# A change to a kernel

A Trainium2 kernel in raw Bass. Each change is traced through the code before it is run; then its result is given, and at the end why.

## The inputs

From the reference program:

~~~python
D_MODEL = 1024
BATCH = 1
SEQ = 256
DEPTH = 2
HEAD_DIM = 64
N_RET_HEADS = 8
N_MOBA_HEADS = 8
RET_WIDTH = N_RET_HEADS * HEAD_DIM
MOBA_WIDTH = N_MOBA_HEADS * HEAD_DIM
RET_CHUNK = 128
MOBA_BLOCK = 256
MOBA_TOPK = 3
MOBA_Q_BLOCK = 64
GMLP_CHUNK = 128
GMLP_GROUPS = 8
GMLP_WIDTH = 2 * D_MODEL
FFN_HIDDEN = 4 * D_MODEL
ROPE_THETA = 10000.0
LN_EPS = 1e-5
N_EVEN = (DEPTH + 1) // 2
N_ODD = DEPTH // 2
DEEPNORM_ALPHA = (2 * DEPTH) ** 0.25
DEEPNORM_BETA = (8 * DEPTH) ** -0.25
IN_COLS = 4 * RET_WIDTH + 3 * MOBA_WIDTH
IN_SPLITS = [RET_WIDTH * i for i in range(1, 5)] + [4 * RET_WIDTH + MOBA_WIDTH * i for i in range(1, 3)]
kernel_name = "retnet_moba_gmlp_deepnorm_hybrid"
_drawn_inputs = setup_inputs
def setup_inputs(seed: int = 0) -> dict:
    key = jax.random.key(seed)
    ks = jax.random.split(key, 18)
    f32 = jnp.float32
    nrm = lambda k, shape, scale: jax.random.normal(k, shape, f32) * scale
    x = jax.random.normal(ks[0], (BATCH, SEQ, D_MODEL), f32)
    offset = jax.random.randint(ks[1], (BATCH, 1), 0, 4096, dtype=jnp.int32)
    positions = offset + jnp.arange(SEQ, dtype=jnp.int32)[None, :]
    return {
        "x": x,
        "positions": positions,
        "ln_gain": 1.0 + nrm(ks[2], (DEPTH, 2, D_MODEL), 0.02),
        "ln_bias": nrm(ks[3], (DEPTH, 2, D_MODEL), 0.02),
        "mix_w_in": nrm(ks[4], (N_EVEN, D_MODEL, IN_COLS), D_MODEL ** -0.5),
        "ret_gn_gain": 1.0 + nrm(ks[5], (N_EVEN, RET_WIDTH), 0.02),
        "mix_w_out": nrm(ks[6], (N_EVEN, RET_WIDTH + MOBA_WIDTH, D_MODEL), (RET_WIDTH + MOBA_WIDTH) ** -0.5 * DEEPNORM_BETA),
        "gmlp_w_uv": nrm(ks[7], (N_ODD, D_MODEL, 2 * GMLP_WIDTH), D_MODEL ** -0.5),
        "gmlp_b_uv": nrm(ks[8], (N_ODD, 2 * GMLP_WIDTH), 0.02),
        "gmlp_ln_gain": 1.0 + nrm(ks[9], (N_ODD, GMLP_WIDTH), 0.02),
        "gmlp_ln_bias": nrm(ks[10], (N_ODD, GMLP_WIDTH), 0.02),
        "gmlp_w_s": nrm(ks[11], (N_ODD, GMLP_GROUPS, GMLP_CHUNK, GMLP_CHUNK), GMLP_CHUNK ** -0.5),
        "gmlp_b_s": 1.0 + nrm(ks[12], (N_ODD, GMLP_GROUPS, GMLP_CHUNK), 0.02),
        "gmlp_w_out": nrm(ks[13], (N_ODD, GMLP_WIDTH, D_MODEL), GMLP_WIDTH ** -0.5 * DEEPNORM_BETA),
        "ffn_w_in": nrm(ks[14], (DEPTH, D_MODEL, FFN_HIDDEN), D_MODEL ** -0.5),
        "ffn_w_out": nrm(ks[15], (DEPTH, FFN_HIDDEN, D_MODEL), FFN_HIDDEN ** -0.5 * DEEPNORM_BETA),
    }
def setup_inputs(seed=0):
    import zlib
    import numpy as np
    out = dict(_drawn_inputs(seed))
    spreads = {}
    factors = {'ret_gn_gain': 23.74,
     'gmlp_b_uv': 8.0,
     'gmlp_ln_gain': 43.006,
     'gmlp_ln_bias': 46.394,
     'gmlp_b_s': 31.0}
    for name, (base, spread) in spreads.items():
        noise = np.random.default_rng([zlib.crc32(name.encode()), seed]).standard_normal(out[name].shape)
        drawn = base * np.exp(spread * noise) if base else spread * noise
        out[name] = __import__('jax').numpy.asarray(drawn.astype(out[name].dtype))
    for name, factor in factors.items():
        out[name] = (out[name] * factor).astype(out[name].dtype)
    return out
~~~

## The kernel

This version passes the check below. Parts that the changes do not touch are left out, as marked.

~~~python
from contextlib import ExitStack
import numpy as np
import concourse.bass as bass
from concourse import mybir
F32 = mybir.dt.float32
F32R = mybir.dt.float32r
I32 = mybir.dt.int32
ALU = mybir.AluOpType
ACT = mybir.ActivationFunctionType
AX_X = mybir.AxisListType.X
P = 128
SEQ = 256
NT = SEQ // P
D = 1024
KD = D // P
HALF_D = D // 2
HEADS = 8
HD = 64
HEAD_PAIRS = HEADS // 2
ROPE_HALF = HD // 2
RW = HEADS * HD
GROUPS = 8
GW = 2048
GM = GW // P
FF = 4096
FM = FF // P
EPS = 1e-5
ALPHA = float((2 * 2) ** 0.25)
QK_SCALE = float(HD) ** -0.5
MASKED = -3.0e38
LNS = 4
PIECES = 4
PW = D // PIECES
EVENTS = NT * PIECES
IN_ORDER = [(t, q) for q in range(PIECES) for t in range(NT)]
LN_ORDER = [(0, 0), (0, 1), (1, 0), (1, 1), (0, 2), (1, 2), (0, 3), (1, 3)]
OUT_ORDER = [(t, q) for t in range(NT) for q in range(PIECES)]
def pieces_in(order, q):
    return 1 + max(order.index((t, p)) for t in range(NT) for p in range(q + 1))
UNIT = 2048
HALF = UNIT // 2
SLOTS = 4
LOOK = 6
N_PROJ, N_OUT, N_FF, N_GV, N_GU, N_GO = 14, 4, 16, 8, 8, 8
U_PROJ = 0
U_OUT = U_PROJ + N_PROJ
U_FA = U_OUT + N_OUT
U_FB = U_FA + N_FF
U_GV = U_FB + N_FF
U_GU = U_GV + N_GV
U_GO = U_GU + N_GU
U_FC = U_GO + N_GO
U_FD = U_FC + N_FF
UNITS = U_FD + N_FF
QB, KB, VB, QA, KA, VA, GA = range(7)
GROUP_COLUMN = [4 * RW, 5 * RW, 6 * RW, 0, RW, 2 * RW, 3 * RW]
ROTATED = (QB, KB, QA, KA)
# ... lines 58 to 71 left out
    def __init__(self, eng, sem):
        self.eng, self.sem, self.n = eng, sem, 0
    def inc(self, ins):
        ins.then_inc(self.sem, 1)
        self.n += 1
        return self.n
    def wait(self, n=None):
        self.eng.wait_ge(self.sem, self.n if n is None else n)
def build(nc, x, positions, ln_gain, ln_bias, mix_w_in, ret_gn_gain, mix_w_out, gmlp_w_uv,
# ... lines 81 to 83 left out
    with ctx:
        def sb(name, shape, dt=F32):
            return ctx.enter_context(nc.sbuf_tensor(name, shape, dt))
        def sem(name):
            return ctx.enter_context(nc.semaphore(name))
# ... lines 89 to 91 left out
        xt_high = sb("xt_high", [P, KD, SEQ], F32R)
        xt_low = sb("xt_low", [P, KD, SEQ], F32R)
        ht_high = sb("ht_high", [P, 4, SEQ], F32R)
        ht_low = sb("ht_low", [P, 4, SEQ], F32R)
        resid = sb("resid", [P, NT, D])
        work = sb("work", [P, NT, D])
        ident = sb("ident", [P, P])
        ones = sb("ones", [P, P])
# ... lines 100 to 115 left out
        causal = area(15360, 3 * P)
# ... lines 117 to 137 left out
        def cols(n):
            a = used_cols[0]
            used_cols[0] += n
            return small[:, a:a + n]
# ... lines 142 to 146 left out
        gn_stats = cols(6 * 2 * HEADS)
        gn_mv = cols(2 * 2 * HEADS)
        gn_rstd = cols(2 * HEADS)
        ln_stats = cols(6 * 2 * NT)
        ln_mv = cols(2 * NT)
        ln_rstd = cols(NT)
        v_stats = cols(6 * 4 * NT)
        v_mv = cols(2 * NT)
        v_rstd = cols(NT)
        half_pi = cols(1)
        ps_y = ctx.enter_context(nc.psum_tensor("ps_y", [P, 4, 512], F32))
        ps_m = ctx.enter_context(nc.psum_tensor("ps_m", [P, 4, 512], F32))
        raw_landed = [sem(f"raw_landed{i}") for i in range(2 * SLOTS)]
        w_high_ready = sem("w_high_ready")
        w_low_ready = sem("w_low_ready")
        w_used = sem("w_used")
# ... lines 163 to 176 left out
        ones_ready = sem("ones_ready")
        dve_step = sem("dve_step")
        half_pi_ready = sem("half_pi_ready")
# ... lines 180 to 184 left out
        xt_low_ready = sem("xt_low_ready")
# ... lines 186 to 202 left out
        gate_silu = sem("gate_silu")
# ... lines 204 to 210 left out
        y_done = sem("y_done")
        ln_var = sem("ln_var")
        ln_std = sem("ln_std")
        ln_done = sem("ln_done")
# ... lines 215 to 238 left out
        w2_v = [ffn_w_out[l].rearrange("(k p) n -> p k n", p=P) for l in range(2)]
        def wide(tile, slot):
            return tile[:, slot, :].rearrange("p (k n) -> p k n", k=4)
        def tall(tile, slot, half):
            return tile[:, slot, half * HALF:(half + 1) * HALF].rearrange("p (k c) -> p k c", k=KD)
        def flat(tile, slot, half):
            return tile[:, slot, half * HALF:(half + 1) * HALF]
        TURN_BANKS = [ps_m[:, 3, 0:PW]] + [ps_y[:, b, 0:PW] for b in range(4)]
        def piece_bank(e):
            return TURN_BANKS[e % len(TURN_BANKS)].rearrange("p (k c) -> p k c", k=2)
        def split_high(act, unit_base, j, i=0):
            u, h = unit_base + j // 2, j % 2
            half = 2 * unit_base + j
            act.wait_ge(raw_landed[half % (2 * SLOTS)], 16 * (u // SLOTS + 1 + i))
            if half >= 2 * SLOTS:
                act.wait_ge(w_used, half - 2 * SLOTS + 1 + 8 * i)
            nc.scalar.activation(flat(w_high, u % SLOTS, h), flat(raw, u % SLOTS, h),
                                 ACT.Copy).then_inc(w_high_ready, 1)
        def split_low(dve, unit_base, j, i=0):
            u, h = unit_base + j // 2, j % 2
            dve.wait_ge(w_high_ready, 2 * unit_base + j + 1 + 8 * i)
            nc.vector.tensor_tensor(flat(w_low, u % SLOTS, h), flat(raw, u % SLOTS, h),
                                    flat(w_high, u % SLOTS, h), ALU.subtract).then_inc(w_low_ready, 1)
        total_halves = 2 * UNITS
        def ahead(step, eng, unit_base, j, i=0):
            half = 2 * unit_base + j + LOOK
            if isinstance(i, int):
                half, i = half + 8 * i, 0
            if half < total_halves:
                step(eng, half // 2, half % 2, i)
        block = ctx.enter_context(nc.Block())
        @block.sync
        def _(sp):
# ... lines 272 to 278 left out
            def load_tall(view, unit_base, n):
                with sp.Fori(0, n // 4) as i:
                    for j in range(8):
                        load(2 * unit_base + j, i, view[:, :, bass.ds((8 * i + j) * P, P)])
            def load_rows(view, unit_base, n):
                with sp.Fori(0, n // 4) as i:
                    for j in range(8):
                        load(2 * unit_base + j, i, view[:, bass.ds(8 * i + j, 1), :])
# ... lines 287 to 336 left out
            for t in range(NT):
                for n in range(2):
                    sp.wait_ge(ln_done, EVENTS * (LNS - 1) + OUT_ORDER.index((t, 2 * n + 1)) + 1)
                    s = slice(n * HALF_D, (n + 1) * HALF_D)
                    sp.dma_start(out_v[:, t, s], resid[:, t, s]).then_inc(out_written[2 * t + n], 16)
            for s in out_written:
                sp.wait_ge(s, 16)
        @block.gpsimd
        def _(pool):
            step = Count(pool, pool_step)
            pool.dma_start(pos_i[:, :], positions.rearrange("a (t p) -> p (a t)", p=P),
                           allow_slow_non_contiguous=True) \
                .then_inc(rope_in_landed, 16)
            pool.dma_start(freq[:, :], inv_freq.partition_broadcast(P)).then_inc(freq_landed, 16)
            step.inc(nc.gpsimd.memset(ident[:, :], 0.0))
            step.inc(nc.gpsimd.memset(causal, 0.0))
            nc.gpsimd.memset(ones[:, :], 1.0).then_inc(ones_ready, 1)
            nc.gpsimd.memset(half_pi, float(np.pi / 2)).then_inc(half_pi_ready, 1)
            step.wait()
            nc.gpsimd.affine_select(out=ident[:, :], in_=ident[:, :], compare_op=ALU.not_equal,
                                    fill=1.0, base=0, pattern=[[-1, P]], channel_multiplier=1) \
# ... lines 358 to 362 left out
            def angle_part(n):
                w = NT * ROPE_HALF
                return work[:, 0, n * w:(n + 1) * w].rearrange("p (t f) -> p t f", t=NT)
# ... lines 366 to 424 left out
        def _(act):
            def ln_scalar(ln, t):
                act.wait_ge(ln_var, NT * ln + t + 1)
                nc.scalar.activation(ln_rstd[:, t:t + 1], ln_rstd[:, t:t + 1], ACT.Sqrt) \
                    .then_inc(ln_std, 1)
            def xt_piece(turned, e, order):
                t, q = order[e]
                act.wait_ge(xt_turned, turned + e + 1)
                nc.scalar.activation(xt_high[:, 2 * q:2 * q + 2, t * P:(t + 1) * P], piece_bank(e),
                                     ACT.Copy).then_inc(xt_high_ready, 1)
            def qk_out(g):
                for t in range(NT):
                    act.wait_ge(qk_turned, NT * ROTATED.index(g) + t + 1)
                    nc.scalar.activation(qk_t[g][:, :, t * P:(t + 1) * P],
                                         ps_m[:, 2 * (g % 2) + t, :].rearrange("p (k c) -> p k c", k=4),
                                         ACT.Copy).then_inc(qk_t_ready, 1)
            def v_out(g):
                act.wait_ge(w_used, 4 * (g + 1))
                for t in range(NT):
                    nc.scalar.activation(v_n[g][:, t, :], ps_m[:, 2 * (g % 2) + t, :],
                                         ACT.Copy).then_inc(v_ready, 1)
# ... lines 446 to 453 left out
            def p_out(h):
                act.wait_ge(p_turned, h + 1)
                nc.scalar.activation(p_moba[:, h, :], ps_y[:, h % 4, 0:3 * P], ACT.Copy) \
                    .then_inc(p_t_ready, 1)
# ... lines 458 to 498 left out
            for t in range(NT):
                nc.scalar.activation(gate[:, t, :], ps_m[:, 2 * (GA % 2) + t, :], ACT.Silu) \
                    .then_inc(gate_silu, 1)
            for j in range(2):
                ahead(split_high, act, U_OUT, j)
# ... lines 504 to 508 left out
            for j in range(2, 4):
                ahead(split_high, act, U_OUT, j)
            def tail(ln, unit_base):
                ahead(split_high, act, unit_base, 0)
                ln_scalar(ln, 0)
                if ln == LNS - 1:
                    ln_scalar(ln, 1)
                    return
                for e in range(EVENTS):
                    if LN_ORDER[e] == (1, 0):
                        ln_scalar(ln, 1)
                    xt_piece(EVENTS * (ln + 1), e, LN_ORDER)
                for j in range(1, 4):
                    ahead(split_high, act, unit_base, j)
            tail(0, U_OUT + 2)
            def tall_stage(unit_base, n, tile_base, finish, ready, after_first=None):
                def tile(i, j):
                    ahead(split_high, act, unit_base, j, i)
                    if isinstance(i, int) and 8 * i + j == 2 * n - 1:
                        for k in range(2):
                            hidden_high(k, ready, 2 * (unit_base + n))
                    act.wait_ge(w_used, 2 * unit_base + 8 * i + j + 1)
                    finish(i, j, ps_m[:, j % 4, 0:SEQ]).then_inc(act_out, 1)
                bodies = n // 4
                first = 0
                if after_first is not None:
                    for j in range(8):
                        tile(0, j)
                    after_first()
                    first = 1
                with act.Fori(first, bodies - 1) as i:
                    for j in range(8):
                        tile(i, j)
                for j in range(8):
                    tile(bodies - 1, j)
            def relu_tile(i, j, bank):
                return nc.scalar.activation(hidden[:, bass.ds(8 * i + j, 1), :].rearrange("p a b -> p (a b)"),
                                            bank, ACT.Relu)
# ... lines 547 to 552 left out
            def rows_stage(ln, unit_base, tiles, ready):
                loops = (tiles - 4) // 8
                if loops > 1:
                    with act.Fori(0, loops) as i:
                        for j in range(8):
                            ahead(split_high, act, unit_base, j, i)
                            hidden_high(j + 2, ready, 2 * unit_base, i)
                for n in range(8 * loops if loops > 1 else 0, tiles - 4):
                    ahead(split_high, act, unit_base, n)
                    hidden_high(n + 2, ready, 2 * unit_base)
                for n in range(tiles - 2, tiles):
                    hidden_high(n, ready, 2 * unit_base)
                tail(ln, unit_base + tiles // 2 - 2)
# ... lines 566 to 598 left out
        def _(dve):
            step = Count(dve, dve_step)
            def xt_piece(turned, e, order):
                t, q = order[e]
                dve.wait_ge(xt_high_ready, turned + e + 1)
                s = (slice(None), slice(2 * q, 2 * q + 2), slice(t * P, (t + 1) * P))
                nc.vector.tensor_tensor(xt_low[s], piece_bank(e), xt_high[s], ALU.subtract) \
                    .then_inc(xt_low_ready, 1)
            def rstd_of(var, out_cols):
                step.inc(nc.vector.tensor_scalar(out_cols, var, EPS, None, ALU.add))
                step.wait()
                return nc.vector.reciprocal(out_cols, out_cols)
            def add_resid(ln, t, n, end):
                if (t, n) == (1, 1):
                    dve.wait_ge(w_used, end)
                else:
                    dve.wait_ge(y_done, 3 * ln + 2 * t + n + 1)
                s = slice(n * HALF_D, (n + 1) * HALF_D)
                step.inc(nc.vector.scalar_tensor_tensor(
                    out=work[:, t, s], in0=resid[:, t, s], scalar=ALPHA, in1=ps_y[:, 2 * t + n, :],
                    op0=ALU.mult, op1=ALU.add))
                step.wait()
                c = 6 * (2 * t + n)
                step.inc(nc.vector.bn_stats(ln_stats[:, c:c + 6], work[:, t, s]))
            def variance(ln, t):
                step.wait()
                mv = ln_mv[:, 2 * t:2 * t + 2]
                step.inc(nc.vector.bn_aggr(mv, ln_stats[:, 12 * t:12 * t + 12]))
                step.wait()
                rstd_of(mv[:, 1:2], ln_rstd[:, t:t + 1]).then_inc(ln_var, 1)
            def centre(e, order):
                t, q = order[e]
                s = slice(q * PW, (q + 1) * PW)
                return step.inc(nc.vector.scalar_tensor_tensor(
                    out=work[:, t, s], in0=work[:, t, s], scalar=ln_mv[:, 2 * t:2 * t + 1],
                    in1=ln_tab[:, 0, s], op0=ALU.subtract, op1=ALU.mult))
            def scale(ln, e, order, centred):
                t, q = order[e]
                s = slice(q * PW, (q + 1) * PW)
                dve.wait_ge(ln_std, NT * ln + t + 1)
                step.wait(centred)
                nc.vector.scalar_tensor_tensor(out=resid[:, t, s], in0=work[:, t, s],
                                               scalar=ln_rstd[:, t:t + 1], in1=ln_tab[:, 1, s],
                                               op0=ALU.mult, op1=ALU.add).then_inc(ln_done, 1)
            def layer_norm(ln, end):
                last = ln == LNS - 1
                order = OUT_ORDER if last else LN_ORDER
                for n in range(2):
                    add_resid(ln, 0, n, end)
                variance(ln, 0)
                dve.wait_ge(tab_landed, 16 * (ln + 1))
                dve.wait_ge(tab2_landed, 16 * (ln + 1))
                first = order.index((1, 0))
                centred = [centre(0, order)]
                for e in range(first):
                    if e + 1 < first:
                        centred.append(centre(e + 1, order))
                    scale(ln, e, order, centred[e])
                add_resid(ln, 1, 0, end)
                if not last:
                    xt_piece(EVENTS * (ln + 1), 0, order)
                add_resid(ln, 1, 1, end)
                variance(ln, 1)
                centred.append(centre(first, order))
                for e in range(first, EVENTS):
                    if e > first and not last:
                        xt_piece(EVENTS * (ln + 1), e - 2, order)
                    if e + 1 < EVENTS:
                        centred.append(centre(e + 1, order))
                    scale(ln, e, order, centred[e])
                if not last:
                    for e in range(EVENTS - 2, EVENTS):
                        xt_piece(EVENTS * (ln + 1), e, order)
            for j, q in ((0, 0), (1, 1), (2, None), (3, 2), (4, 3), (5, None)):
                if q is not None:
                    for t in range(NT):
                        xt_piece(0, NT * q + t, IN_ORDER)
                split_low(dve, 0, j)
            def rope(g):
                dve.wait_ge(w_used, 4 * (g + 1))
                r = ROTATED.index(g)
                if r == 0:
                    dve.wait_ge(rope_tab_ready, 4)
                for t in range(NT):
                    if r > 0:
                        dve.wait_ge(rope_added, NT * (r - 1) + t + 1)
                    src = ps_m[:, 2 * (g % 2) + t, :].rearrange("p (h d) -> p h d", h=HEADS)
                    a = work[:, t, 0:RW].rearrange("p (h d) -> p h d", h=HEADS)
                    b = work[:, t, RW:2 * RW].rearrange("p (h d) -> p h d", h=HEADS)
                    wide_cos = cos2[:, t:t + 1, :].to_broadcast([P, HEADS, HD])
                    wide_sin = sin2[:, t:t + 1, :].to_broadcast([P, HEADS, HD])
                    nc.vector.tensor_tensor(a, src, wide_cos, ALU.mult).then_inc(rope_products, 1)
                    for to, of in ((slice(0, ROPE_HALF), slice(ROPE_HALF, HD)),
                                   (slice(ROPE_HALF, HD), slice(0, ROPE_HALF))):
                        nc.vector.tensor_tensor(b[:, :, to], src[:, :, of], wide_sin[:, :, to],
                                                ALU.mult).then_inc(rope_products, 1)
            def moba_mask(batch):
                if batch == 0:
                    dve.wait_ge(consts_ready, 2)
                for h in range(4 * batch, 4 * batch + 4):
                    dve.wait_ge(moba_scores, h + 1)
                    nc.vector.tensor_tensor(p_moba[:, h, :], ps_y[:, h % 4, 0:3 * P], causal,
                                            ALU.add).then_inc(moba_masked, 1)
                hs = slice(4 * batch, 4 * batch + 4)
                dve.wait_ge(moba_masked, 4 * batch + 4)
                for t, s in ((1, slice(0, 2 * P)), (0, slice(2 * P, 3 * P))):
                    step.inc(nc.vector.tensor_reduce(mx[:, t * HEADS:(t + 1) * HEADS][:, hs], p_moba[:, hs, s],
                                                     AX_X, ALU.max))
                step.wait()
                two = lambda c: c.rearrange("p (t h) -> p t h", t=2)[:, :, hs]
                nc.vector.tensor_scalar(two(neg_mx), two(mx), -QK_SCALE, None, ALU.mult).then_inc(moba_max, 1)
# ... lines 710 to 718 left out
            def per_head(c):
                return c.unsqueeze(2).to_broadcast([P, HEADS, HD])
# ... lines 721 to 752 left out
                    step.inc(nc.vector.tensor_tensor(y, y, per_head(gn_rstd[:, t * HEADS:(t + 1) * HEADS]),
                                                     ALU.mult))
                step.wait()
            for j in range(2 * N_PROJ):
                if j == 2:
                    rope(QB)
                ahead(split_low, dve, 0, j)
                if j in (8, 16, 20):
                    rope(j // 4 - 1)
                if j == 12:
                    moba_mask(0)
                if j == 14:
# ... lines 765 to 793 left out
            for j in range(2, 4):
                ahead(split_low, dve, U_OUT, j)
            def tail(ln, unit_base):
                ahead(split_low, dve, unit_base, 0)
                layer_norm(ln, 2 * unit_base + 4)
                for j in range(1, 4):
                    ahead(split_low, dve, unit_base, j)
            tail(0, U_OUT + 2)
            def tall_stage(unit_base, n):
                with dve.Fori(0, n // 4) as i:
                    for j in range(8):
                        ahead(split_low, dve, unit_base, j, i)
# ... lines 806 to 811 left out
            def rows_stage(ln, unit_base, tiles, seen, between=None):
                for n in range(2):
                    hidden_low(n, seen)
                loops = (tiles - 4) // 8
                if loops > 1:
                    with dve.Fori(0, loops) as i:
                        for j in range(8):
                            ahead(split_low, dve, unit_base, j, i)
                            hidden_low(j + 2, seen, i)
                if between is not None:
                    between()
                for n in range(8 * loops if loops > 1 else 0, tiles - 4):
                    ahead(split_low, dve, unit_base, n)
                    hidden_low(n + 2, seen)
                for n in range(tiles - 2, tiles):
                    hidden_low(n, seen)
                tail(ln, unit_base + tiles // 2 - 2)
# ... lines 829 to 863 left out
            def normalise(m):
                for t in range(NT):
                    nc.vector.tensor_scalar(vn_tile[:, m % 2, t, :], v_gate[:, t, m * P:(m + 1) * P],
                                            v_mv[:, 2 * t:2 * t + 1], v_rstd[:, t:t + 1],
                                            ALU.subtract, ALU.mult).then_inc(vn_ready, 1)
# ... lines 869 to 889 left out
        def _(pe):
            def turn(bank, src, n=4):
                for c in range(n):
                    last = nc.tensor.transpose(bank[:, c * P:(c + 1) * P], src[:, c * P:(c + 1) * P], ident[:, :])
                return last
            def turn_piece(turned, e, order):
                t, q = order[e]
                if e >= len(TURN_BANKS):
                    pe.wait_ge(xt_low_ready, turned + e - len(TURN_BANKS) + 1)
                turn(TURN_BANKS[e % len(TURN_BANKS)], resid[:, t, q * PW:(q + 1) * PW], 2) \
                    .then_inc(xt_turned, 1)
            def turn_ln(ln, e):
                pe.wait_ge(ln_done, EVENTS * ln + e + 1)
                turn_piece(EVENTS * (ln + 1), e, LN_ORDER)
            def wide_half(slot, quarter, banks):
                hi, lo = wide(w_high, slot), wide(w_low, slot)
                for k in (2 * quarter, 2 * quarter + 1):
                    k4 = k % 4
                    for t in range(NT):
                        s = slice(t * P, (t + 1) * P)
                        out_b = banks[t]
                        nc.tensor.matmul(out_b, xt_high[:, k, s], hi[:, k4, :], start=(k == 0), stop=False)
                        nc.tensor.matmul(out_b, xt_high[:, k, s], lo[:, k4, :], start=False, stop=False)
                        mm = nc.tensor.matmul(out_b, xt_low[:, k, s], hi[:, k4, :], start=False,
                                              stop=(k == KD - 1))
                return mm
            def turn_input(q):
                pe.wait_ge(x_landed[q], 16)
                for t in range(NT):
                    turn_piece(0, NT * q + t, IN_ORDER)
# ... lines 920 to 937 left out
            def scores_ret(pair):
                for h in (2 * pair, 2 * pair + 1):
                    rows = slice((h % 2) * HD, (h % 2 + 1) * HD)
                    if h >= 4:
                        pe.wait_ge(ret_decayed, h - 3)
                    q, k = qk_t[QA][rows, pair, :], qk_t[KA][rows, pair, :]
                    bank = ps_y[:, h % 4, :]
                    nc.tensor.matmul(bank[:, 0:2 * P], k[:, 0:P], q[:, 0:2 * P], start=True, stop=True)
                    nc.tensor.matmul(bank[:, 2 * P:3 * P], k[:, P:2 * P], q[:, P:2 * P], start=True, stop=True) \
                        .then_inc(ret_scores, 1)
# ... lines 948 to 965 left out
            def values_ret():
                pe.wait_ge(v_ready, 2 * NT)
                for h in range(HEADS):
                    pe.wait_ge(ret_decayed, h + 1)
                    c = slice(h * HD, (h + 1) * HD)
                    w = p_ret[:, h, :]
                    nc.tensor.matmul(ps_m[:, 2, c], w[:, 0:P], v_n[VA][:, 0, c], start=True, stop=True)
                    nc.tensor.matmul(ps_m[:, 3, c], w[:, P:2 * P], v_n[VA][:, 0, c], start=True, stop=False)
                    mm = nc.tensor.matmul(ps_m[:, 3, c], w[:, 2 * P:3 * P], v_n[VA][:, 1, c],
                                          start=False, stop=True)
                mm.then_inc(ret_out, 1)
            def turn_moba_output():
                for t in range(NT):
                    pe.wait_ge(y_moba_ready, t + 1)
                    turn(ps_y[:, t, :], y_moba[:, t, :]).then_inc(c_turned, 1)
# ... lines 981 to 1016 left out
                    scores_ret(3)
                if j == 25:
                    values_ret()
            def rows_products(stationary, t, n, slot, half, start, stop):
                (hi, lo) = stationary
                s = slice(t * P, (t + 1) * P)
                c = slice(n * HALF_D, (n + 1) * HALF_D)
                bank = ps_y[:, 2 * t + n, :]
                wh, wl = flat(w_high, slot, half)[:, c], flat(w_low, slot, half)[:, c]
                nc.tensor.matmul(bank, hi[:, s], wh, start=start, stop=False)
                nc.tensor.matmul(bank, hi[:, s], wl, start=False, stop=False)
                return nc.tensor.matmul(bank, lo[:, s], wh, start=False, stop=stop)
            def rows_half(unit_base, j, stationary, start):
                for t in range(NT):
                    for n in range(2):
                        mm = rows_products(stationary, t, n, (unit_base + j // 2) % SLOTS, j % 2, start, False)
                mm.then_inc(w_used, 1)
            def rows_tail(ln, unit_base, stationary, ready):
                for t in range(NT):
                    for n in range(2):
                        for j in range(4):
                            if t == 0 and n == 0:
                                pe.wait_ge(w_low_ready, 2 * unit_base + j + 1)
                                ready(j)
                            mm = rows_products(stationary(j), t, n, (unit_base + j // 2) % SLOTS, j % 2,
                                               False, j == 3)
                            if (t, n) == (1, 1):
                                mm.then_inc(w_used, 1)
                                if j == 1 and ln < LNS - 1:
                                    turn_ln(ln, 0)
                                    turn_ln(ln, 1)
                        if (t, n) != (1, 1):
                            mm.then_inc(y_done, 1)
            pe.wait_ge(ret_decayed, HEADS)
            for j in range(4):
                pe.wait_ge(w_low_ready, 2 * U_OUT + j + 1)
                rows_half(U_OUT, j, (ht_high[:, j, :], ht_low[:, j, :]), j == 0)
                if j == 1:
                    for t in range(NT):
                        pe.wait_ge(y_ret_ready, t + 1)
                        turn(ps_m[:, 2 + t, :], y_ret[:, t, :]).then_inc(c_turned, 1)
            pe.wait_ge(c_low_ready, 2 * NT)
            rows_tail(0, U_OUT + 2, lambda j: (xt_high[:, j, :], xt_low[:, j, :]), lambda j: None)
            def tall_products(slot, half, bank, ks=range(KD)):
                hi, lo = tall(w_high, slot, half), tall(w_low, slot, half)
                for k in ks:
# ... lines 1063 to 1066 left out
            def tall_stage(unit_base, n, tile_base, ln, after_first=None):
                def tile(i, j):
                    pe.wait_ge(w_low_ready, 2 * unit_base + 8 * i + j + 1)
                    if not (isinstance(i, int) and tile_base + 8 * i + j < 4):
                        pe.wait_ge(act_out, tile_base + 8 * i + j - 3)
                    tall_products((unit_base + j // 2) % SLOTS, j % 2, ps_m[:, j % 4, 0:SEQ]) \
                        .then_inc(w_used, 1)
                turn_between = {(0, 1): 4, (0, 2): 5, (1, 1): 6, (2, 0): 7}
                for e in (2, 3):
                    turn_ln(ln, e)
                pe.wait_ge(w_low_ready, 2 * unit_base + 3)
                for q in range(PIECES):
                    pe.wait_ge(xt_low_ready, EVENTS * (ln + 1) + pieces_in(LN_ORDER, q))
                    for j in range(3):
                        mm = tall_products((unit_base + j // 2) % SLOTS, j % 2, ps_m[:, j, 0:SEQ],
                                           (2 * q, 2 * q + 1))
                        if q == PIECES - 1:
                            mm.then_inc(w_used, 1)
                        if (q, j) in turn_between:
                            turn_ln(ln, turn_between[q, j])
                for j in range(3, 8):
                    tile(0, j)
                if after_first is not None:
                    after_first()
                with pe.Fori(1, n // 4) as i:
                    for j in range(8):
                        tile(i, j)
            def rows_stage(ln, unit_base, tiles, seen, between=None):
                def ready(j, i=0):
                    pe.wait_ge(ht_low_ready, seen + j + 1 + 8 * i)
                for j in range(4):
                    pe.wait_ge(w_low_ready, 2 * unit_base + j + 1)
                    ready(j)
                    rows_half(unit_base, j, (ht_high[:, j, :], ht_low[:, j, :]), j == 0)
                if between is not None:
                    between()
                loops = (tiles - 8) // 8
                if loops > 1:
                    with pe.Fori(0, loops) as i:
                        for j in range(4, 12):
                            pe.wait_ge(w_low_ready, 2 * unit_base + 8 * i + j + 1)
                            ready(j, i)
                            rows_half(unit_base, j, (ht_high[:, j % 4, :], ht_low[:, j % 4, :]), False)
                for j in range(4 + (8 * loops if loops > 1 else 0), tiles - 4):
                    pe.wait_ge(w_low_ready, 2 * unit_base + j + 1)
                    ready(j)
                    rows_half(unit_base, j, (ht_high[:, j % 4, :], ht_low[:, j % 4, :]), False)
                if between is not None:
                    pe.wait_ge(spatial_add_ready, GM)
                rows_tail(ln, unit_base + tiles // 2 - 2, lambda j: (ht_high[:, j, :], ht_low[:, j, :]),
                          lambda j: ready(tiles - 4 + j))
# ... lines 1118 to 1134 left out
            pe.wait_ge(act_out, FM)
            pe.wait_ge(ws_t_ready, 3)
            rows_stage(1, U_FB, FM, 0, row_sum_products)
            for e in (2, 3):
                turn_ln(1, e)
            for j in range(2 * N_GV):
                g, q = j // 4, j % 4
                if g == 0:
                    if q in (1, 2):
                        turn_ln(1, 2 + 2 * q)
                        turn_ln(1, 3 + 2 * q)
                    pe.wait_ge(xt_low_ready, 2 * EVENTS + pieces_in(LN_ORDER, q))
                if q == 0 and g >= 2:
                    pe.wait_ge(v_biased, NT * (g - 1))
                pe.wait_ge(w_low_ready, 2 * U_GV + j + 1)
                wide_half((U_GV + j // 2) % SLOTS, q, [ps_m[:, 2 * (g % 2) + t, :] for t in range(NT)]) \
                    .then_inc(w_used, 1)
            def mix_tile(m):
                pe.wait_ge(vn_ready, 2 * m + 2)
# ... lines 1154 to 1175 left out
_INS = ["x", "positions", "ln_gain", "ln_bias", "mix_w_in", "ret_gn_gain", "mix_w_out", "gmlp_w_uv",
# ... lines 1177 to 1184 left out
def kernel(**inputs):
# ... lines 1186 to 1190 left out
    args = [nc.dram_tensor(f"in_{name}", a.shape, mybir.dt.from_np(a.dtype), kind="ExternalInput").ap()
            for name, a in arrays.items()]
    args.append(nc.dram_tensor("out_0", (1, SEQ, D), F32, kind="ExternalOutput").ap())
# ... lines 1194 to 1197 left out
~~~

## The check

Each version is built for the chip and then run in the instruction-level simulator with its race detector on. The run must end, and the outputs must be finite and agree with the reference within bounds. A version can fail by a data race, a semaphore race, a deadlock, NaN or inf, wrong values, a read of memory that it has not written, or a refusal by the build. The simulator fills memory that was never written with NaN and refuses most reads of bytes that still belong to an earlier tile.

## Change 1, to the kernel above

~~~diff
--- before.py
+++ after.py
@@ -35,6 +35,9 @@
 IN_ORDER = [(t, q) for q in range(PIECES) for t in range(NT)]
 LN_ORDER = [(0, 0), (0, 1), (1, 0), (1, 1), (0, 2), (1, 2), (0, 3), (1, 3)]
 OUT_ORDER = [(t, q) for t in range(NT) for q in range(PIECES)]
+LN_ORDERS = [LN_ORDER, OUT_ORDER, LN_ORDER, OUT_ORDER]
+Y_BLOCKS = [(0, 0, 512), (0, 512, 512), (1, 0, 512), (1, 512, 256), (1, 768, 256)]
+LAST_BLOCK = len(Y_BLOCKS) - 1
 def pieces_in(order, q):
     return 1 + max(order.index((t, p)) for t in range(NT) for p in range(q + 1))
 UNIT = 2048
@@ -147,7 +150,7 @@
         gn_stats = cols(6 * 2 * HEADS)
         gn_mv = cols(2 * 2 * HEADS)
         gn_rstd = cols(2 * HEADS)
-        ln_stats = cols(6 * 2 * NT)
+        ln_stats = cols(6 * 4 * NT)
         ln_mv = cols(2 * NT)
         ln_rstd = cols(NT)
         v_stats = cols(6 * 4 * NT)
@@ -156,6 +159,8 @@
         half_pi = cols(1)
         ps_y = ctx.enter_context(nc.psum_tensor("ps_y", [P, 4, 512], F32))
         ps_m = ctx.enter_context(nc.psum_tensor("ps_m", [P, 4, 512], F32))
+        def y_bank(b):
+            return ps_m[:, 1, 0:Y_BLOCKS[b][2]] if b == LAST_BLOCK else ps_y[:, b, 0:Y_BLOCKS[b][2]]
         raw_landed = [sem(f"raw_landed{i}") for i in range(2 * SLOTS)]
         w_high_ready = sem("w_high_ready")
         w_low_ready = sem("w_low_ready")
@@ -344,14 +349,14 @@
         @block.gpsimd
         def _(pool):
             step = Count(pool, pool_step)
+            step.inc(nc.gpsimd.memset(ident[:, :], 0.0))
+            step.inc(nc.gpsimd.memset(causal, 0.0))
+            nc.gpsimd.memset(ones[:, :], 1.0).then_inc(ones_ready, 1)
+            nc.gpsimd.memset(half_pi, float(np.pi / 2)).then_inc(half_pi_ready, 1)
             pool.dma_start(pos_i[:, :], positions.rearrange("a (t p) -> p (a t)", p=P),
                            allow_slow_non_contiguous=True) \
                 .then_inc(rope_in_landed, 16)
             pool.dma_start(freq[:, :], inv_freq.partition_broadcast(P)).then_inc(freq_landed, 16)
-            step.inc(nc.gpsimd.memset(ident[:, :], 0.0))
-            step.inc(nc.gpsimd.memset(causal, 0.0))
-            nc.gpsimd.memset(ones[:, :], 1.0).then_inc(ones_ready, 1)
-            nc.gpsimd.memset(half_pi, float(np.pi / 2)).then_inc(half_pi_ready, 1)
             step.wait()
             nc.gpsimd.affine_select(out=ident[:, :], in_=ident[:, :], compare_op=ALU.not_equal,
                                     fill=1.0, base=0, pattern=[[-1, P]], channel_multiplier=1) \
@@ -515,9 +520,9 @@
                     ln_scalar(ln, 1)
                     return
                 for e in range(EVENTS):
-                    if LN_ORDER[e] == (1, 0):
+                    if LN_ORDERS[ln][e] == (1, 0):
                         ln_scalar(ln, 1)
-                    xt_piece(EVENTS * (ln + 1), e, LN_ORDER)
+                    xt_piece(EVENTS * (ln + 1), e, LN_ORDERS[ln])
                 for j in range(1, 4):
                     ahead(split_high, act, unit_base, j)
             tail(0, U_OUT + 2)
@@ -608,22 +613,24 @@
                 step.inc(nc.vector.tensor_scalar(out_cols, var, EPS, None, ALU.add))
                 step.wait()
                 return nc.vector.reciprocal(out_cols, out_cols)
-            def add_resid(ln, t, n, end):
-                if (t, n) == (1, 1):
+            def add_resid(ln, block, end):
+                if block == LAST_BLOCK:
                     dve.wait_ge(w_used, end)
                 else:
-                    dve.wait_ge(y_done, 3 * ln + 2 * t + n + 1)
-                s = slice(n * HALF_D, (n + 1) * HALF_D)
+                    dve.wait_ge(y_done, LAST_BLOCK * ln + block + 1)
+                t, start, width = Y_BLOCKS[block]
+                s = slice(start, start + width)
                 step.inc(nc.vector.scalar_tensor_tensor(
-                    out=work[:, t, s], in0=resid[:, t, s], scalar=ALPHA, in1=ps_y[:, 2 * t + n, :],
+                    out=work[:, t, s], in0=resid[:, t, s], scalar=ALPHA, in1=y_bank(block),
                     op0=ALU.mult, op1=ALU.add))
                 step.wait()
-                c = 6 * (2 * t + n)
-                step.inc(nc.vector.bn_stats(ln_stats[:, c:c + 6], work[:, t, s]))
+                for q in range(start // PW, (start + width) // PW):
+                    c = 6 * (4 * t + q)
+                    step.inc(nc.vector.bn_stats(ln_stats[:, c:c + 6], work[:, t, q * PW:(q + 1) * PW]))
             def variance(ln, t):
                 step.wait()
                 mv = ln_mv[:, 2 * t:2 * t + 2]
-                step.inc(nc.vector.bn_aggr(mv, ln_stats[:, 12 * t:12 * t + 12]))
+                step.inc(nc.vector.bn_aggr(mv, ln_stats[:, 24 * t:24 * t + 24]))
                 step.wait()
                 rstd_of(mv[:, 1:2], ln_rstd[:, t:t + 1]).then_inc(ln_var, 1)
             def centre(e, order):
@@ -641,34 +648,35 @@
                                                scalar=ln_rstd[:, t:t + 1], in1=ln_tab[:, 1, s],
                                                op0=ALU.mult, op1=ALU.add).then_inc(ln_done, 1)
             def layer_norm(ln, end):
-                last = ln == LNS - 1
-                order = OUT_ORDER if last else LN_ORDER
-                for n in range(2):
-                    add_resid(ln, 0, n, end)
+                order = LN_ORDERS[ln]
+                first = order.index((1, 0))
+                lows = [0]
+                def low_parts(upto):
+                    while lows[0] <= upto and ln < LNS - 1:
+                        xt_piece(EVENTS * (ln + 1), lows[0], order)
+                        lows[0] += 1
+                for block in (0, 1):
+                    add_resid(ln, block, end)
                 variance(ln, 0)
                 dve.wait_ge(tab_landed, 16 * (ln + 1))
                 dve.wait_ge(tab2_landed, 16 * (ln + 1))
-                first = order.index((1, 0))
                 centred = [centre(0, order)]
                 for e in range(first):
                     if e + 1 < first:
                         centred.append(centre(e + 1, order))
                     scale(ln, e, order, centred[e])
-                add_resid(ln, 1, 0, end)
-                if not last:
-                    xt_piece(EVENTS * (ln + 1), 0, order)
-                add_resid(ln, 1, 1, end)
+                add_resid(ln, 2, end)
+                low_parts(first // 2 - 1)
+                add_resid(ln, 3, end)
+                add_resid(ln, 4, end)
                 variance(ln, 1)
                 centred.append(centre(first, order))
                 for e in range(first, EVENTS):
-                    if e > first and not last:
-                        xt_piece(EVENTS * (ln + 1), e - 2, order)
+                    scale(ln, e, order, centred[e])
                     if e + 1 < EVENTS:
                         centred.append(centre(e + 1, order))
-                    scale(ln, e, order, centred[e])
-                if not last:
-                    for e in range(EVENTS - 2, EVENTS):
-                        xt_piece(EVENTS * (ln + 1), e, order)
+                    low_parts(e - 1)
+                low_parts(EVENTS - 1)
             for j, q in ((0, 0), (1, 1), (2, None), (3, 2), (4, 3), (5, None)):
                 if q is not None:
                     for t in range(NT):
@@ -753,12 +761,11 @@
                     step.inc(nc.vector.tensor_tensor(y, y, per_head(gn_rstd[:, t * HEADS:(t + 1) * HEADS]),
                                                      ALU.mult))
                 step.wait()
+            rope_at = {2: QB, 8: KB, 16: QA, 20: KA}
             for j in range(2 * N_PROJ):
-                if j == 2:
-                    rope(QB)
+                if j in rope_at:
+                    rope(rope_at[j])
                 ahead(split_low, dve, 0, j)
-                if j in (8, 16, 20):
-                    rope(j // 4 - 1)
                 if j == 12:
                     moba_mask(0)
                 if j == 14:
@@ -900,18 +907,20 @@
                     .then_inc(xt_turned, 1)
             def turn_ln(ln, e):
                 pe.wait_ge(ln_done, EVENTS * ln + e + 1)
-                turn_piece(EVENTS * (ln + 1), e, LN_ORDER)
-            def wide_half(slot, quarter, banks):
+                turn_piece(EVENTS * (ln + 1), e, LN_ORDERS[ln])
+            def wide_products(slot, quarter, t, bank):
                 hi, lo = wide(w_high, slot), wide(w_low, slot)
+                s = slice(t * P, (t + 1) * P)
                 for k in (2 * quarter, 2 * quarter + 1):
                     k4 = k % 4
-                    for t in range(NT):
-                        s = slice(t * P, (t + 1) * P)
-                        out_b = banks[t]
-                        nc.tensor.matmul(out_b, xt_high[:, k, s], hi[:, k4, :], start=(k == 0), stop=False)
-                        nc.tensor.matmul(out_b, xt_high[:, k, s], lo[:, k4, :], start=False, stop=False)
-                        mm = nc.tensor.matmul(out_b, xt_low[:, k, s], hi[:, k4, :], start=False,
-                                              stop=(k == KD - 1))
+                    nc.tensor.matmul(bank, xt_high[:, k, s], hi[:, k4, :], start=(k == 0), stop=False)
+                    nc.tensor.matmul(bank, xt_high[:, k, s], lo[:, k4, :], start=False, stop=False)
+                    mm = nc.tensor.matmul(bank, xt_low[:, k, s], hi[:, k4, :], start=False,
+                                          stop=(k == KD - 1))
+                return mm
+            def wide_half(slot, quarter, banks):
+                for t in range(NT):
+                    mm = wide_products(slot, quarter, t, banks[t])
                 return mm
             def turn_input(q):
                 pe.wait_ge(x_landed[q], 16)
@@ -1017,37 +1026,37 @@
                     scores_ret(3)
                 if j == 25:
                     values_ret()
-            def rows_products(stationary, t, n, slot, half, start, stop):
+            def rows_products(stationary, block, slot, half, start, stop):
                 (hi, lo) = stationary
+                t, first_col, width = Y_BLOCKS[block]
                 s = slice(t * P, (t + 1) * P)
-                c = slice(n * HALF_D, (n + 1) * HALF_D)
-                bank = ps_y[:, 2 * t + n, :]
+                c = slice(first_col, first_col + width)
+                bank = y_bank(block)
                 wh, wl = flat(w_high, slot, half)[:, c], flat(w_low, slot, half)[:, c]
                 nc.tensor.matmul(bank, hi[:, s], wh, start=start, stop=False)
                 nc.tensor.matmul(bank, hi[:, s], wl, start=False, stop=False)
                 return nc.tensor.matmul(bank, lo[:, s], wh, start=False, stop=stop)
             def rows_half(unit_base, j, stationary, start):
-                for t in range(NT):
-                    for n in range(2):
-                        mm = rows_products(stationary, t, n, (unit_base + j // 2) % SLOTS, j % 2, start, False)
+                for block in range(len(Y_BLOCKS)):
+                    mm = rows_products(stationary, block, (unit_base + j // 2) % SLOTS, j % 2, start, False)
                 mm.then_inc(w_used, 1)
             def rows_tail(ln, unit_base, stationary, ready):
-                for t in range(NT):
-                    for n in range(2):
-                        for j in range(4):
-                            if t == 0 and n == 0:
-                                pe.wait_ge(w_low_ready, 2 * unit_base + j + 1)
-                                ready(j)
-                            mm = rows_products(stationary(j), t, n, (unit_base + j // 2) % SLOTS, j % 2,
-                                               False, j == 3)
-                            if (t, n) == (1, 1):
-                                mm.then_inc(w_used, 1)
-                                if j == 1 and ln < LNS - 1:
-                                    turn_ln(ln, 0)
-                                    turn_ln(ln, 1)
-                        if (t, n) != (1, 1):
-                            mm.then_inc(y_done, 1)
+                for block in range(len(Y_BLOCKS)):
+                    for j in range(4):
+                        if block == 0:
+                            pe.wait_ge(w_low_ready, 2 * unit_base + j + 1)
+                            ready(j)
+                        mm = rows_products(stationary(j), block, (unit_base + j // 2) % SLOTS, j % 2,
+                                           False, j == 3)
+                        if block == LAST_BLOCK:
+                            mm.then_inc(w_used, 1)
+                    if block < LAST_BLOCK:
+                        mm.then_inc(y_done, 1)
+                    if block == LAST_BLOCK - 1 and ln < LNS - 1:
+                        turn_ln(ln, 0)
+                        turn_ln(ln, 1)
             pe.wait_ge(ret_decayed, HEADS)
+            pe.wait_ge(gate_silu, NT)
             for j in range(4):
                 pe.wait_ge(w_low_ready, 2 * U_OUT + j + 1)
                 rows_half(U_OUT, j, (ht_high[:, j, :], ht_low[:, j, :]), j == 0)
@@ -1135,15 +1144,20 @@
             pe.wait_ge(act_out, FM)
             pe.wait_ge(ws_t_ready, 3)
             rows_stage(1, U_FB, FM, 0, row_sum_products)
-            for e in (2, 3):
-                turn_ln(1, e)
-            for j in range(2 * N_GV):
+            turn_ln(1, 2)
+            turn_ln(1, 3)
+            for t in range(NT):
+                for q in range(4):
+                    if t == 0:
+                        pe.wait_ge(w_low_ready, 2 * U_GV + q + 1)
+                    pe.wait_ge(xt_low_ready, 2 * EVENTS + 4 * t + q + 1)
+                    mm = wide_products((U_GV + q // 2) % SLOTS, q, t, ps_m[:, t, :])
+                    if t == 1:
+                        mm.then_inc(w_used, 1)
+                    for e in {(0, 2): (4,), (0, 3): (5, 6), (1, 0): (7,)}.get((t, q), ()):
+                        turn_ln(1, e)
+            for j in range(4, 2 * N_GV):
                 g, q = j // 4, j % 4
-                if g == 0:
-                    if q in (1, 2):
-                        turn_ln(1, 2 + 2 * q)
-                        turn_ln(1, 3 + 2 * q)
-                    pe.wait_ge(xt_low_ready, 2 * EVENTS + pieces_in(LN_ORDER, q))
                 if q == 0 and g >= 2:
                     pe.wait_ge(v_biased, NT * (g - 1))
                 pe.wait_ge(w_low_ready, 2 * U_GV + j + 1)
~~~

### Trace

1. Hunks in order.
   - Constants: `LN_ORDERS` gives `OUT_ORDER` to ln 1 and 3. `Y_BLOCKS` has five blocks and `LAST_BLOCK` is 4.
   - `ln_stats` grows from 24 to 48 columns.
   - `y_bank(4)` is `ps_m[:, 1, 0:256]`; blocks 0-3 stay in `ps_y`.
   - Pool: four memsets move ahead of two DMAs.
   - ACT `tail`: the order comes from `LN_ORDERS[ln]`.
   - DVE `add_resid`, `variance`, `layer_norm`: per block, `y_done` counts 4 per ln, and `low_parts` is new.
   - DVE projection loop: `rope` runs before `ahead`.
   - PE: `wide_products` goes per `t`, `rows_products`, `rows_half` and `rows_tail` go per block, and turns 0 and 1 come before the last block. A `gate_silu` wait is added.
   - PE GV stage: group 0 runs t outermost, with turns 4-7 between products.

2. Columns: 24 columns of 4 bytes are added to `small`. Its width and the area it sits in are left out, so the total cannot be formed. `bn_aggr` reads `24*t : 24*t+24`, and both rows are written by four `bn_stats` over equal 256-wide pieces. The `step.wait()` in `variance` closes the read.

3. Pool: the memsets write `ident`, `causal`, `ones` and `half_pi`; the DMAs write `pos_i` and `freq`. `step.wait()` still precedes `affine_select`. Nothing is lost.

4. Rope placement: `rope_at` gives KB=1 at j=8, QA=3 at 16, KA=4 at 20, the same as `j // 4 - 1`. At j=8 the low splits have reached half 13, and `rope(1)` waits for `w_used` 8. At j=20 they have reached half 25, and the wait is 20. PE is not starved.

5. Does block 4 overwrite live data in `ps_m` bank 1? In the U_OUT stage the gate (GA=6, so banks 0 and 1) sits there. The new `pe.wait_ge(gate_silu, NT)` closes that. The y_ret turns use banks 2 and 3. Before U_FB, `pe.wait_ge(act_out, FM)` covers all 32 relu reads. The bank of `row_sum_products` is left out, as are the waits before U_GO and U_FD, so they are not judged.

6. `y_done`: blocks 0-3 increment it, four per ln, and DVE waits `4*ln + block + 1`. Block 4 waits `w_used` at `end`, as the last block did before. The counts agree. Turn 0 writes `ps_m` 3 and turn 1 writes `ps_y` 0. Turn 1 waits for `ln_done` `8*ln+2`, which comes after `add_resid(ln, 0)` and its `step.wait()`.

7. Is the read of block 4 finished before bank 1 is reused? For ln 0 and 2 the tall stage waits for `xt_low_ready` +3. The third low piece is (1, 0), issued after `add_resid(4)` and its step wait. For ln 1 the t=1 products wait for 16+5, which is also a t=1 piece. Both are ordered.

8. Progress for `LN_ORDER` (ln 0): first=2. DVE `low_parts(0)` needs turn 0, which PE issues after block 3. At e=3 it needs low 2, hence turn 2, which needs `ln_done` 3, already given. At e=5, low 4 needs turn 4, after (q,j)=(0,1), which needs only xt_low 3 and `w_low_ready` `2*unit_base+3`. DVE supplies that weight count before `layer_norm` through the j=0 `ahead`. At e=7, low 6 needs turn 6, after q=1 products that wait for xt_low 4. Low 7 needs turn 7 after (2,0), which waits for 6. No cycle here.

9. Progress for ln 1, where order and interleave are both new. How many weight halves are split when DVE enters `layer_norm(1)`? `rows_stage(1, U_FB, 32)` has loops=3, which reaches half 2*U_FB+23+6=2*U_FB+29. Then n=24..27 reach 2*U_FB+33, which is 2*U_GV+1 as U_GV=U_FB+16. `tail` receives U_FB+14=U_GV-2, and its j=0 `ahead` splits half 2*(U_GV-2)+6=2*U_GV+2. So `w_low_ready` stands at 2*U_GV+3. Half 2*U_GV+3 belongs to `for j in range(1, 4)`, which both DVE and ACT run only after their whole layer-norm part.

10. PE after `rows_stage`: turns 2 and 3 are issued. Then t=0:
   - q=0 waits for `w_low_ready` 2*U_GV+1 and xt_low 17: met.
   - q=1 waits for +2 and 18: met by `low_parts(1)`.
   - q=2 waits for +3 and 19: met; turn 4 follows.
   - q=3 waits for `2 * U_GV + 3 + 1` = 2*U_GV+4.

   Turns 5 and 6 stand after the (0,3) products, and turn 7 after (1,0).

11. Can DVE get out of `layer_norm(1)` to give that fourth half? With first=4, iteration e=6 calls `low_parts(5)`. `xt_piece(16, 5, order)` waits for `xt_high_ready` 16+5+1=22. ACT's `xt_piece` 5 waits for `xt_turned` 22, which is turn 5 on PE. Turn 5 is behind PE's wait for `w_low_ready` 2*U_GV+4. DVE's split of half 2*U_GV+3 is behind `low_parts(7)`. ACT's `split_high` of that half is likewise behind its eight `xt_piece` calls. The three engines wait in a ring.

12. Is there another source of the increment? `w_low_ready` is incremented in the printed code only by `split_low`, once per half and in order. `split_low` for that half also needs `w_high_ready` from ACT, which is stuck at piece 5. The old loop issued turns 4 and 5 at q=1, and 6 and 7 at q=2, before any wait for the fourth half. `layer_norm` could then finish. That explains why the version before ran through.

13. Remaining: groups 1 onward start at j=4 and their waits are unchanged. ln 2 follows the pattern of step 8, ln 3 has no turns, and `low_parts` does nothing there.

14. Weighing: the printed lines up to layer norm 1 show no fault. The unseen parts (the width of `small`, the bank of the row sums) carry a small risk of another letter. The ring of step 11 depends on no timing: PE waits for half 2*U_GV+3, DVE and ACT hold that half behind pieces 5-7, and those pieces need PE's turns. The forecast is that the run never ends, stopping in GV's group 0 at (t, q)=(0, 3).

Verdict before the run: it deadlocks (chance of passing: 3 in 100).

### Result

The version failed with a data race.

~~~text
PsumBankConflict: PSUM bank conflict (core 0): PE WRITE(ps_y) and the earlier DVE READ(ps_y) both use PSUM bank 2, partitions 0-31, and nothing orders them: the earlier instruction is DVE instruction #321 and engine PE is only synchronized with DVE instructions through #320.
Prior Instruction I-3140 : DVE TensorScalarPtr wait:S[y_done]>=7 out=[dt.float32@work_set+1024:[[2048, 128], [1, 512]]] in=[dt.float32@resid_set+1024:[[2048, 128], [1, 512]], 1.4142135623730951, dt.float32@ps_y_set+1024:[[2048, 128], [1, 512]]] op0=AluOpType.mult reverse0=False op1=AluOpType.add reverse1=False apply_transpose=False is_tensor_scalar_addr=False is_scalar_tensor_tensor=True is_tensor_tensor_scan=False negate_second_output=False  update:S[dve_step]++1
Current Instruction I-5428 :  PE Matmult wait:S[ln_done]>=12 out=[dt.float32@ps_y_set+1024:[[2048, 128], [1, 128]]] in=[dt.float32@ident_set:[[128, 128], [1, 128]], dt.float32@resid_set+768:[[2048, 128], [1, 128]]] start_tensor_calc=True stop_tensor_calc=True is_transpose=True tile_size=(128, 128) tile_position=(0, 0) 
~~~

## Trying a fix

The message pairs PE's turn 3 of layer norm 1 with DVE's read in `add_resid(1, 2, end)`. PE waits for `ln_done` 12 = 8 + 3 + 1 and `TURN_BANKS[3]` is `ps_y` bank 2. The read, DVE #321, waits for `y_done` 7 = 4 + 2 + 1. Giving ln 1 `OUT_ORDER` moved `first` to 4, so `ln_done` 12 comes before block 2 is added and PE knows DVE only through #320. Turn 3 needs a wait that follows this read. Low piece 1 follows its `step.wait()`, and product (0, 1) waits for that piece, `xt_low_ready` 18, so turn 3 fits behind that product. Turn 4 waits for 13, past every add. The ring of steps 9 to 11 is also real: turns 5 to 7 must precede the wait for `2 * U_GV + 4`.

~~~diff
--- before.py
+++ after.py
@@ -1146,5 +1146,4 @@
             rows_stage(1, U_FB, FM, 0, row_sum_products)
             turn_ln(1, 2)
-            turn_ln(1, 3)
             for t in range(NT):
                 for q in range(4):
@@ -1155,5 +1154,5 @@
                     if t == 1:
                         mm.then_inc(w_used, 1)
-                    for e in {(0, 2): (4,), (0, 3): (5, 6), (1, 0): (7,)}.get((t, q), ()):
+                    for e in {(0, 1): (3,), (0, 2): (4, 5, 6, 7)}.get((t, q), ()):
                         turn_ln(1, e)
             for j in range(4, 2 * N_GV):
~~~

Low pieces 0 and 1 need only turns 0 and 1, so product (0, 1) can run, and turn 3 then follows the read of bank 2. Product (0, 2) needs low piece 2 and the third weight half, both available. Turns 4 to 7 then let DVE and ACT finish and split the fourth half. Bank reuse waits remain in `turn_piece`. The main risk is the left-out code around U_GO and U_FD, which may meet block 4 in `ps_m` bank 1. Chance of passing: 76 in 100.

The patched version passed the check.

The passing run confirms the order of turn 3 after the block 2 read; the ring was never run by itself, and the patched version was not run on a chip. The patch cures both faults. It gives up some interleaving: turn 3 follows product (0, 1), and turns 5 to 7 precede (0, 3). "turns 5 to 7 must precede the wait for `2 * U_GV + 4`" is too strict: with those turns left in place, the fourth half could instead be split before `layer_norm` and ACT's pieces, in both `tail` functions.

## Why change 1 failed

The rule that decides the case stands in the message: two engines use one PSUM bank, and nothing orders them. A count of `ln_done` proves nothing that DVE does after that increment. Under `LN_ORDER` event 3 was (1, 1), scaled after every `add_resid`, so its count covered the read.

The second fault has its own rule: a wait must not stand before work that its own increment needs. The old loop issued the last turns before it waited for the fourth half.

A chip could be harmed by the race too: the transpose can overwrite sums not yet read, and the Trainium skill's PSUM page says two engines in one bank and quadrant at once raise `PSUM_COLLISION`.

The trace in hindsight. Step 10 passed over the race with "turns 2 and 3 are issued". It asked only whether the waits would be met, never which bank each turn writes. Step 6 had made that check for turns 0 and 1 and stopped there. Setting `TURN_BANKS[3]` beside `LN_ORDERS[1][3]` = (0, 3) and the place of `add_resid(ln, 2, end)` would have shown the unordered read.

The ring of steps 9 to 12 recounts correctly from the printed code. It was not run, because the checker stopped at turn 3, which PE issues before the GV products. The patched version does not have it: turns 4 to 7 stand after product (0, 2), before the wait for the fourth half. So step 14 went wrong in the verdict by leaving the earlier fault out, though a deadlock did lie behind it.

To carry over. When a change reorders events that rotate through PSUM banks, list for each event its bank, the last reader of that bank, and whether some count that the writing engine has waited for by then, at this event or earlier, is incremented after that read. Do this for the events before a suspected deadlock as well.
